# A change to a kernel

A Trainium2 kernel in Tile for eight cores. Each change is traced through the code before it is run; then its result is given, and at the end why.

## The inputs

From the reference program:

~~~python
D_MODEL = 2048
BATCH = 1
SEQ = 256
DEPTH = 1
GRID_W = 64
MEM_LEN = 256
Q_BLOCK = 128
ROPE_THETA = 10000.0
A_HEADS = 8
A_KV_HEADS = 2
A_GROUP = A_HEADS // A_KV_HEADS
A_HEAD_DIM = 128
A_WIDTH = A_HEADS * A_HEAD_DIM
B_HEADS = 8
B_Q_RANK = 512
B_KV_RANK = 512
B_NOPE = 128
B_ROPE = 64
B_V = 128
B_WIDTH = B_HEADS * B_V
MIX_WIDTH = A_WIDTH + B_WIDTH
COLS_QA = A_HEADS * A_HEAD_DIM
COLS_KA = A_KV_HEADS * A_HEAD_DIM
COLS_VA = A_KV_HEADS * A_HEAD_DIM
COLS_CQ = B_Q_RANK
COLS_CKV = B_KV_RANK
COLS_KR = B_ROPE
IN_COLS = COLS_QA + COLS_KA + COLS_VA + COLS_CQ + COLS_CKV + COLS_KR
SPLITS = (COLS_QA,
          COLS_QA + COLS_KA,
          COLS_QA + COLS_KA + COLS_VA,
          COLS_QA + COLS_KA + COLS_VA + COLS_CQ,
          COLS_QA + COLS_KA + COLS_VA + COLS_CQ + COLS_CKV)
MEM_HEADS = 4
MEM_HEAD_DIM = 128
MEM_WIDTH = MEM_HEADS * MEM_HEAD_DIM
D_FF = 4 * D_MODEL
ALPHA = (2.0 * DEPTH) ** 0.25
BETA = (8.0 * DEPTH) ** -0.25
LN_EPS = 1e-5
def setup_float32(seed: int = 0) -> dict:
    key = jax.random.key(0)
    ks = jax.random.split(key, 24)
    f32 = jnp.float32
    def w(k, fan_in, fan_out, scale=1.0):
        return jax.random.normal(k, (DEPTH, fan_in, fan_out), f32) * (fan_in ** -0.5) * scale
    def gain(k, n):
        return 1.0 + 0.02 * jax.random.normal(k, (DEPTH, n), f32)
    def bias(k, n):
        return 0.02 * jax.random.normal(k, (DEPTH, n), f32)
    return {
        "x": jax.random.normal(ks[0], (BATCH, SEQ, D_MODEL), f32),
        "mem": jax.random.normal(ks[1], (BATCH, MEM_LEN, D_MODEL), f32),
        "w_in": w(ks[2], D_MODEL, IN_COLS),
        "g_qa": gain(ks[3], A_HEAD_DIM),
        "g_ka": gain(ks[4], A_HEAD_DIM),
        "g_cq": gain(ks[5], B_Q_RANK),
        "w_uq": w(ks[6], B_Q_RANK, B_HEADS * (B_NOPE + B_ROPE)),
        "g_ckv": gain(ks[7], B_KV_RANK),
        "w_ukv": w(ks[8], B_KV_RANK, B_HEADS * (B_NOPE + B_V)),
        "w_out": w(ks[9], MIX_WIDTH, D_MODEL, BETA),
        "ln1_g": gain(ks[10], D_MODEL),
        "ln1_b": bias(ks[11], D_MODEL),
        "mem_ln_g": gain(ks[12], D_MODEL),
        "mem_ln_b": bias(ks[13], D_MODEL),
        "w_q_mem": w(ks[14], D_MODEL, MEM_WIDTH),
        "w_kv_mem": w(ks[15], D_MODEL, 2 * MEM_WIDTH),
        "w_o_mem": w(ks[16], MEM_WIDTH, D_MODEL, BETA),
        "ln2_g": gain(ks[17], D_MODEL),
        "ln2_b": bias(ks[18], D_MODEL),
        "w_mlp_in": w(ks[19], D_MODEL, D_FF, BETA),
        "w_mlp_out": w(ks[20], D_FF, D_MODEL, BETA),
        "ln3_g": gain(ks[21], D_MODEL),
        "ln3_b": bias(ks[22], D_MODEL),
    }
def setup_float32(seed=0):
    import zlib
    import numpy as np
    out = dict(_drawn_inputs(seed))
    spreads = {}
    factors = {'g_qa': 8.0,
     'g_ka': 8.0,
     'g_cq': 8.0,
     'g_ckv': 8.0,
     'ln1_g': 2.848,
     'ln1_b': 2.895,
     'mem_ln_g': 8.0,
     'mem_ln_b': 26.151,
     'ln2_g': 7.607,
     'ln2_b': 7.651,
     'ln3_g': 7.657,
     'ln3_b': 7.822}
    for name, (base, spread) in spreads.items():
        noise = np.random.default_rng([zlib.crc32(name.encode()), seed]).standard_normal(out[name].shape)
        drawn = base * np.exp(spread * noise) if base else spread * noise
        out[name] = __import__('jax').numpy.asarray(drawn.astype(out[name].dtype))
    for name, factor in factors.items():
        out[name] = (out[name] * factor).astype(out[name].dtype)
    return out
def setup_inputs():
    return {k: jnp.asarray(v).astype(jnp.bfloat16) for k, v in setup_float32(0).items()}
~~~

## The kernel

This version passes the check below. Lines that stand in the diff are not repeated here, as marked.

~~~python
import numpy as np
from concourse import mybir, bass
BF = mybir.dt.bfloat16
F32 = mybir.dt.float32
FR = mybir.dt.float32r
F16 = mybir.dt.float16
A = mybir.AluOpType
AF = mybir.ActivationFunctionType
AX = mybir.AxisListType
ALPHA = 2.0 ** 0.25
def input_shard_spec():
    r = ("core_a", "core_b", "hbm")
    return {
        "mem": (None, r, None),
        "w_uq": (None, None, r),
        "w_ukv": (None, None, r),
        "w_kv_mem": (None, None, r),
# ... lines 18 to 50 stand in the diff
    out = outs[0][0]
    import ml_dtypes
    trig_np, cf_np = _consts()
    selj_np = (np.arange(4)[:, None] == np.arange(128)[None] // 32).astype(ml_dtypes.bfloat16)
    selj_d = nc.inline_tensor(selj_np, name="selj_c")
# ... lines 56 to 64 stand in the diff
        def T(shape, dt, name, tag=None, bufs=None):
            kw = {}
            if tag:
                kw["tag"] = tag
            if bufs:
                kw["bufs"] = bufs
# ... lines 71 to 81 stand in the diff
                tc.add_manual_dep(i.ins, pending[0].ins.name, mybir.DependencyInfo(mybir.DependencyClass.Sync, mybir.DependencyReason.DATA), reason="send first")
                pending.clear()
# ... lines 84 to 94 stand in the diff
        def wslice(dst, off, n):
            load(dst, kview(ins["w_in"][0, :, bass.ds(off, n)]))
        wslice(win1[:, 0], pid * 128 + 1536, 128)
        wuq_b = T([128, 4, 256], BF, "wuq_b")
        load(wuq_b[:, :, 0:192], kview(ins["w_uq"][0]))
        wukv_b = T([128, 4, 256], BF, "wukv_b")
        load(wukv_b[:], kview(ins["w_ukv"][0]))
        gv = T([128, 10], BF, "gv")
        with nc.allow_non_contiguous_dma("small vectors"):
            load(gv[:, 2:6], ins["g_cq"][0].rearrange("(k p) -> p k", p=128))
# ... lines 105 to 114 stand in the diff
        g.tensor_copy(ones[:], onesf[:])
# ... lines 116 to 129 stand in the diff
                pe.matmul(p[:], lhsT=w[:, k, :], rhs=xT[:, k, :], start=(k == 0), stop=(k == 15))
# ... lines 131 to 203 stand in the diff
        def up(w, c0, base, name):
            p = psum([128, 256], F32, name)
# ... lines 206 to 262 stand in the diff
            pr = T([128, 2, 256], F16, nm + "pr", "smp", 1)
            for t in range(2):
                v.reciprocal(rs[:, t:t + 1], sm[:, t:t + 1])
                v.tensor_scalar(pr[:, t], e[:, t], rs[:, t:t + 1], None, A.mult)
            return pr
        def attend(pr, vt, oT, nm):
            ptp = psum([128, 2, 256], F16, nm + "ptp")
            for t in range(2):
                for sb in range(2):
                    pe.transpose(ptp[:, sb, t * 128:(t + 1) * 128], pr[:, t, sb * 128:(sb + 1) * 128], idh[:])
            pT = T([128, 2, 256], F16, nm + "pT", "smt", 1)
            v.tensor_copy(pT[:], ptp[:])
            po = psum([128, 256], F32, nm + "po")
            for sb in range(2):
                pe.matmul(po[:], lhsT=vt[:, sb, :], rhs=pT[:, sb, :], start=(sb == 0), stop=(sb == 1))
            s.activation(oT, po[:], AF.Copy)
        def rms_rope(p, gcol, name, full):
            rg = T([128, 256], F32, name + "_g", "rr_g", 1)
            v.tensor_scalar(rg[:], p[:], gvf[:, gcol:gcol + 1], None, A.mult)
            sq = T([128, 256], FR, name + "_sq", "rr_sq", 1)
            s.activation(sq[:], p[:], AF.Square)
            sw = psum([128, 256], F32, name + "_sw")
            pe.matmul(sw[:], lhsT=permf, rhs=rg[:], start=True, stop=True)
            ss = psum([128, 256], F32, name + "_ss")
            if full:
                pe.matmul(ss[:], lhsT=ones[:], rhs=sq[:], start=True, stop=True)
            else:
                for t in range(2):
                    pe.matmul(ss[:, 2 * t:2 * t + 2], lhsT=sq[:, t * 128:(t + 1) * 128], rhs=ones[:, 0:2], start=True, stop=True)
            t1 = T([128, 256], F32, name + "_t1", "rr_t1", 1)
            v.tensor_tensor(t1[:], rg[:], cosa, A.mult)
# ... lines 294 to 310 stand in the diff
        v.tensor_tensor(qA[:], q1[:], q2[:], A.add)
        rqA = T([128, 4], F32, "rqA")
        rstd(rqA[:], qss[:, 0:4], 128.0, 0)
        v.tensor_scalar(rqA[:], rqA[:], 128.0 ** -0.5, None, A.mult)
# ... lines 315 to 337 stand in the diff
            v.scalar_tensor_tensor(nv[:], ms[:, 0:1], ms[:, 0:1], ms[:, 1:2], A.mult, A.subtract)
# ... lines 339 to 436 stand in the diff
                j, m = k // 4, k % 4
# ... lines 438 to 443 stand in the diff
        vm = T([128, 2, 512], F16, "vm")
        pvm = psum([128, 2, 512], F16, "pvm")
# ... lines 446 to 458 stand in the diff
        ppm = psum([128, 2, 128], F16, "ppm")
        for mb in range(2):
# ... lines 461 to 486 stand in the diff
        for h in range(4):
            w = T([128, 2, 2048], BF, f"w2_{h}", "L8", 6)
# ... lines 489 to 513 stand in the diff
        allgather(fin, x3[:])
        ov = out.rearrange("(t r p) (j f) -> j t p r f", t=2, r=8, j=4)
        for j in range(4):
            for t in range(2):
                q0 = 32 * j + 16 * t
                eng = nc.sync if t == 0 else nc.scalar
                eng.dma_start(ov[j, t], fin[q0:q0 + 16])
~~~

## The check

Each version is built for the chip and then run in the instruction-level simulator with its race detector on. The run must end, and the outputs must be finite and agree with the reference within bounds. A version can fail by a data race, a semaphore race, a deadlock, NaN or inf, wrong values, a read of memory that it has not written, or a refusal by the build. The simulator fills memory that was never written with NaN and refuses most reads of bytes that still belong to an earlier tile. Tile gives a tile its slot at its first write; tiles of one tag take their slots in the order in which the code first writes them, while other ready work may be reordered; a deadlock over slots is found when the kernel is built. The race detector takes semaphore waits and drains, with what follows from them, as order. Queue order serves between TensorE's matmuls and transposes, except in the row-tile case below; on another engine it does not order a compute instruction's write after an earlier compute instruction's read, whatever the distance. It also counts as data races, when nothing orders them, two engines on one PSUM bank and 32-partition quadrant, reads included; two matmuls from different row tiles of one tiling mode into one bank and quadrant; and two Pool instructions in which different Q7 cores both read or both write the same 16 partitions, the cores being counted from each operand's start partition. A wait on an engine's compute instruction covers its earlier compute instructions. Most reads of SBUF or PSUM bytes last written under another tensor's name are refused, padding included.

## Change 1, to the kernel above

~~~diff
--- before.py
+++ after.py
@@ -18,33 +18,26 @@
         "w_mlp_in": (None, None, r),
         "w_mlp_out": (None, r, None),
     }
-def _angles(rot):
-    row = np.repeat(np.arange(4, dtype=np.float32), 64)
-    col = np.tile(np.arange(64, dtype=np.float32), 4)
-    q = rot // 4
-    f = (10000.0 ** (-np.arange(q, dtype=np.float32) / q)).astype(np.float32)
-    return np.concatenate([row[:, None] * f, col[:, None] * f], -1).astype(np.float32)
 def _consts():
-    aa = _angles(128).T
-    cosa = np.repeat(np.cos(aa), 2, 0)
-    sina = np.repeat(np.sin(aa), 2, 0)
-    sina[0::2] *= -1
-    ab = _angles(64).T
-    cosb = np.repeat(np.cos(ab), 2, 0)
-    sinb = np.repeat(np.sin(ab), 2, 0)
-    sinb[0::2] *= -1
-    csb = np.concatenate([cosb, sinb], 0)
-    trig = np.concatenate([cosa, sina, csb], 1).astype(np.float32)
+    def table(rot, fn, signed):
+        q = rot // 4
+        f = (10000.0 ** (-np.arange(q, dtype=np.float32) / q)).astype(np.float32)
+        t = np.zeros((rot, 64), np.float32)
+        t[:rot // 2, :4] = np.repeat(fn(np.arange(4, dtype=np.float32)[None] * f[:, None]), 2, 0)
+        t[rot // 2:] = np.repeat(fn(np.arange(64, dtype=np.float32)[None] * f[:, None]), 2, 0)
+        if signed:
+            t[0::2] *= -1
+        return t
+    trig = np.concatenate([table(128, np.cos, False), table(128, np.sin, True),
+                           np.concatenate([table(64, np.cos, False), table(64, np.sin, True)], 0)], 1)
     p = np.arange(128)
     ident = np.eye(128)
     perm = (p[:, None] == (p[None, :] ^ 1)) * 1.0
     dup = ((p[:, None] % 64) == (p[None, :] % 64)) * 1.0
-    blk = ((p[:, None] % 32) == (p[None, :] % 32)) * 0.25
-    cf = np.concatenate([ident, perm, dup, blk], 1).astype(np.float32)
+    blk = ((p[:, None] % 32) == (p[None, :] % 32)) * (1.0 / 2048)
     m = np.arange(32)
     sel = [((p[:, None] % 16) == (m[None, :] % 16)) * ((m[None, :] // 16) == t) for t in range(2)]
-    sel = np.concatenate(sel, 1).astype(np.float32)
-    return trig, np.concatenate([cf, sel], 1)
+    return trig.astype(np.float32), np.concatenate([ident, perm, dup, blk] + sel, 1)
 def kernel(tc, ins, outs):
     nc = tc.nc
     G = [list(range(8))]
@@ -56,9 +49,8 @@
     m = np.arange(32)
     own_np = np.stack([np.concatenate([(np.arange(128)[:, None] == 16 * c + m[None] % 16) * (m[None] // 16 == t) for t in range(2)], 1) for c in range(8)]).astype(ml_dtypes.bfloat16)
     own_d = nc.inline_tensor(own_np.reshape(1024, 64), name="own_c")
-    idb_d = nc.inline_tensor(np.eye(128).astype(ml_dtypes.bfloat16), name="idb_c")
     trig_d = nc.inline_tensor(trig_np, name="trig_c")
-    cf_d = nc.inline_tensor(cf_np, name="cf_c")
+    cf_d = nc.inline_tensor(cf_np.astype(ml_dtypes.bfloat16), name="cf_c")
     v, s, g, pe = nc.vector, nc.scalar, nc.gpsimd, nc.tensor
     nc.scalar.preload_act_table_set("natural_log_exp_and_others")
     with tc.manual_schedule(), tc.tile_pool(name="sb", bufs=1) as P, tc.tile_pool(name="ps", bufs=8, space=bass.MemoryType.PSUM) as PS:
@@ -71,11 +63,10 @@
             return P.tile(shape, dt, name=name, **kw)
         def psum(shape, dt, name):
             return PS.tile(shape, dt, name=name, tag="b")
-        pid = nc.sync.partition_id()
         dma = nc.sync.dma_start
         pending = []
-        def gate(trig):
-            pending[:] = [trig]
+        def gate(inst):
+            pending[:] = [inst]
         def load(dst, src):
             i = dma(dst, src)
             if pending:
@@ -84,11 +75,16 @@
             return i
         def kview(src):
             return src.rearrange("(k p) c -> p k c", p=128)
-        idb = T([128, 128], BF, "idb")
-        load(idb[:], idb_d[:])
+        def xload(q):
+            load(x_sb[:, :, q * 512:(q + 1) * 512], ins["x"][0, :, q * 512:(q + 1) * 512].rearrange("(t p) c -> p t c", p=128))
         x_sb = T([128, 2, 2048], BF, "x_sb", "L8", 6)
-        for q in range(4):
-            load(x_sb[:, :, q * 512:(q + 1) * 512], ins["x"][0, :, q * 512:(q + 1) * 512].rearrange("(t p) c -> p t c", p=128))
+        xload(0)
+        cf = T([128, 576], BF, "cf")
+        load(cf[:], cf_d[:])
+        for q in range(1, 4):
+            xload(q)
+        idb, selb = cf[:, 0:128], cf[:, 512:576]
+        pid = nc.sync.partition_id()
         xT = T([128, 16, 256], BF, "xT", "L8", 6)
         win1 = T([128, 2, 16, 128], BF, "win1", "L8", 6)
         win2 = T([128, 2, 16, 128], BF, "win2", "L8", 6)
@@ -105,10 +101,12 @@
             load(gv[:, 6:10], ins["g_ckv"][0].rearrange("(k p) -> p k", p=128))
             load(gv[:, 0:1], ins["g_qa"][0].rearrange("(p o) -> p o", o=1))
             load(gv[:, 1:2], ins["g_ka"][0].rearrange("(p o) -> p o", o=1))
-        selj = T([4, 128], BF, "selj")
-        load(selj[:], selj_d[:])
-        own = T([128, 64], BF, "own")
-        load(own[:], own_d[bass.ds(pid * 128, 128), :])
+        wkr = T([128, 16, 128], BF, "wkr", "kr4")
+        load(wkr[:, :, 0:64], kview(ins["w_in"][0, :, 2560:2624]))
+        trs = T([128, 192], F32, "trs")
+        load(trs[:], trig_d[:])
+        wz = T([128, 512], BF, "wz")
+        g.memset(wz[:], 0.0)
         onesf = T([128, 128], F32, "onesf")
         g.memset(onesf[:], 1.0)
         ones = T([128, 128], FR, "ones")
@@ -116,14 +114,29 @@
         eps = T([128, 2], F32, "eps")
         g.memset(eps[:, 0:1], 1e-6)
         g.memset(eps[:, 1:2], 1e-5)
+        def warm(n):
+            pw = psum([128, 512], F32, "pw")
+            for _ in range(n):
+                pe.matmul(pw[:], lhsT=wz[:, 0:128], rhs=wz[:], start=True, stop=True)
+        mats = T([128, 512], F32, "mats")
+        g.tensor_copy(mats[:], cf[:, 0:512])
+        idf, permf, dupf, blkf = [mats[:, 128 * i:128 * i + 128] for i in range(4)]
+        idh = T([128, 128], F16, "idh")
+        g.tensor_copy(idh[:], idb)
+        selh = T([128, 64], F16, "selh")
+        g.tensor_copy(selh[:], selb)
+        ida = T([128, 128], F32, "ida")
+        g.tensor_scalar(ida[:], idb, ALPHA, None, A.mult)
+        warm(8)
         for kb in range(4):
             pt = psum([128, 4, 256], BF, "pt_x")
             for k4 in range(4):
                 k = kb * 4 + k4
                 for t in range(2):
-                    pe.transpose(pt[:, k4, t * 128:(t + 1) * 128], x_sb[:, t, k * 128:(k + 1) * 128], idb[:])
+                    pe.transpose(pt[:, k4, t * 128:(t + 1) * 128], x_sb[:, t, k * 128:(k + 1) * 128], idb)
             v.tensor_copy(xT[:, kb * 4:kb * 4 + 2], pt[:, 0:2])
             s.activation(xT[:, kb * 4 + 2:kb * 4 + 4], pt[:, 2:4], AF.Copy)
+        warm(5)
         def projT(w, name):
             p = psum([128, 256], F32, name)
             for k in range(16):
@@ -131,73 +144,81 @@
             return p
         pc = projT(win1[:, 0], "pc")
         c_own = T([128, 256], FR, "c_own")
-        v.tensor_copy(c_own[:], pc[:])
-        px = psum([128, 512], F32, "px")
-        for t in range(2):
-            for j in range(4):
-                pe.matmul(px[32 * j:32 * j + 32, :], lhsT=own[:, 32 * t:32 * t + 32], rhs=x_sb[:, t, j * 512:(j + 1) * 512], start=(t == 0), stop=(t == 1))
-        x_l = T([128, 512], BF, "x_l")
-        s.activation(x_l[:], px[:], AF.Copy)
+        c_done = v.tensor_copy(c_own[:], pc[:])
+        def allgather(dst, src):
+            with tc.collective(replica_groups=G, shared_outs=[dst[:]], sems=1) as cc:
+                cc.remote_dma_broadcast_einops(dst[:], src, remote_sem=cc.sems[0], repeat="R p f -> S p R f")
+                cc.wait_inc(cc.sems[0], 16, acquire=[dst[:]])
         for e in range(2):
             g.tensor_copy(wuq_b[:, :, 192 + e:256:2], wuq_b[:, :, 129 - e:192:2])
+        cT = T([128, 8, 256], FR, "cT", "G8", 2)
+        allgather(cT, c_own[:])
+        for e in range(2):
+            g.tensor_copy(wkr[:, :, 64 + e:128:2], wkr[:, :, 1 - e:64:2])
+        trig = T([128, 3, 4, 64], F32, "trig")
+        def expand(i, p0, p1, rows):
+            src = trs[p0:p1, 64 * i:64 * i + 64]
+            if rows:
+                src = src[:, 0:4].rearrange("p (r o) -> p r o", o=1).to_broadcast([p1 - p0, 4, 64])
+            else:
+                src = src.rearrange("p (o c) -> p o c", o=1).to_broadcast([p1 - p0, 4, 64])
+            g.tensor_copy(trig[p0:p1, i], src)
+        for q in range(4):
+            expand(2, 32 * q, 32 * q + 32, q % 2 == 0)
+        for i in range(2):
+            expand(i, 0, 64, True)
+            expand(i, 64, 128, False)
+        cosa, sina, csb = [trig[:, i].rearrange("p r c -> p (r c)") for i in range(3)]
         gvf = T([128, 10], F32, "gvf")
-        g.tensor_copy(gvf[:], gv[:])
-        cT = T([128, 8, 256], FR, "cT", "G8", 2)
-        with tc.collective(replica_groups=G, shared_outs=[cT[:]], sems=1) as cc:
-            cc.remote_dma_broadcast_einops(cT[:], c_own[:], remote_sem=cc.sems[0], repeat="R p f -> S p R f")
-            trig_c = cc.last_trigger
-            cc.wait_inc(cc.sems[0], 16, acquire=[cT[:]])
+        v.tensor_copy(gvf[:], gv[:])
         wuq = T([128, 4, 256], FR, "wuq")
         wukv = T([128, 4, 256], FR, "wukv")
         for k in range(4):
+            s.activation(wukv[:, k], wukv_b[:, k], AF.Copy, scale=gvf[:, 6 + k:7 + k])
             v.tensor_scalar(wuq[:, k], wuq_b[:, k], gvf[:, 2 + k:3 + k], None, A.mult)
-            s.activation(wukv[:, k], wukv_b[:, k], AF.Copy, scale=gvf[:, 6 + k:7 + k])
-        gate(trig_c)
-        trig = T([128, 768], F32, "trig")
-        cosa, sina, csb = trig[:, 0:256], trig[:, 256:512], trig[:, 512:768]
-        wkr = T([128, 16, 128], BF, "wkr", "kr4")
-        load(wkr[:, :, 0:64], kview(ins["w_in"][0, :, 2560:2624]))
-        load(csb, trig_d[:, 512:768])
-        cf = T([128, 576], F32, "cf")
-        load(cf[:], cf_d[:])
+        gate(c_done)
         grp = pid // 4
         wslice(win2[:, 0], grp * 128 + 1024, 128)
-        load(trig[:, 0:512], trig_d[:, 0:512])
         wslice(win1[:, 1], pid * 128, 128)
         wslice(win2[:, 1], grp * 128 + 1280, 128)
         mem_l = T([128, 512], BF, "mem_l")
         for j in range(4):
             load(mem_l[32 * j:32 * j + 32, :], ins["mem"][0, :, j * 512:(j + 1) * 512])
-        vecs = T([4, 8, 512], BF, "vecs")
+        own = T([128, 64], BF, "own")
+        load(own[:], own_d[bass.ds(pid * 128, 128), :])
+        selj = T([4, 128], BF, "selj")
+        load(selj[:], selj_d[:])
+        vecs = {}
         LNV = ["mem_ln", "ln1", "ln2", "ln3"]
-        for i, nm in enumerate(LNV):
+        def load_vec(i):
+            vecs[i] = T([4, 2, 512], BF, f"vecs{i}", "vecs", 2)
             for e, sfx in enumerate("gb"):
-                load(vecs[:, 2 * i + e, :], ins[nm + "_" + sfx][0].rearrange("(j f) -> j f", j=4))
+                load(vecs[i][:, e, :], ins[LNV[i] + "_" + sfx][0].rearrange("(j f) -> j f", j=4))
         def bcast_ln(i):
-            t_ = T([128, 2, 512], BF, f"lnv{i}")
+            t_ = T([128, 2, 512], BF, f"lnv{i}", "lnv", 2)
             for e in range(2):
                 pb = psum([128, 512], F32, "pb")
-                pe.matmul(pb[:], lhsT=selj[:], rhs=vecs[:, 2 * i + e, :], start=True, stop=True)
+                pe.matmul(pb[:], lhsT=selj[:], rhs=vecs[i][:, e, :], start=True, stop=True)
                 s.activation(t_[:, e], pb[:], AF.Copy)
             return t_
+        load_vec(0)
+        load_vec(1)
         wout = T([128, 2, 2048], BF, "wout")
-        for i in range(2):
-            load(wout[:, 1 - i], ins["w_out"][0, bass.ds(pid * 128 + 1024 * (1 - i), 128), :])
-        wkm = T([128, 16, 128], BF, "wkm")
-        load(wkm[:], kview(ins["w_kv_mem"][0]))
-        for e in range(2):
-            g.tensor_copy(wkr[:, :, 64 + e:128:2], wkr[:, :, 1 - e:64:2])
-        idf = cf[:, 0:128]
-        permf, dupf, blkf = cf[:, 128:256], cf[:, 256:384], cf[:, 384:512]
-        idh = T([128, 128], F16, "idh")
-        g.tensor_copy(idh[:], idf)
-        selb = T([128, 64], BF, "selb")
-        g.tensor_copy(selb[:], cf[:, 512:576])
-        selh = T([128, 64], F16, "selh")
-        g.tensor_copy(selh[:], cf[:, 512:576])
+        for i in (1, 0):
+            load(wout[:, i], ins["w_out"][0, bass.ds(pid * 128 + 1024 * i, 128), :])
+        load_vec(2)
+        load_vec(3)
         def rstd(dst, src, n, ec):
             s.activation(dst, src, AF.Ln, bias=eps[:, ec:ec + 1], scale=1.0 / n)
             s.activation(dst, dst, AF.Exp, scale=-0.5)
+        pkr = projT(wkr, "pkr")
+        krc = T([128, 256], F32, "krc", "c1", 1)
+        v.tensor_tensor(krc[:], pkr[:], csb, A.mult)
+        pkd = psum([128, 256], F32, "pkd")
+        pe.matmul(pkd[:], lhsT=dupf, rhs=krc[:], start=True, stop=True)
+        krd = T([128, 256], FR, "krd")
+        s.activation(krd[:], pkd[:], AF.Copy)
+        warm(6)
         sqc = [T([128, 4, 256], FR, f"sqc{i}", f"pa{i}") for i in range(2)]
         s.activation(sqc[1][:], cT[:, 4:8], AF.Square)
         v.tensor_tensor(sqc[0][:], cT[:, 0:4], cT[:, 0:4], A.mult)
@@ -206,57 +227,48 @@
             for k in range(4):
                 pe.matmul(p[:], lhsT=w[:, k, c0:c0 + 128], rhs=cT[:, base + k, :], start=(k == 0), stop=(k == 3))
             return p
+        def sumsq(sq, name):
+            p = psum([128, 256], F32, name)
+            for k in range(4):
+                pe.matmul(p[:], lhsT=ones[:], rhs=sq[:, k, :], start=(k == 0), stop=(k == 3))
+            return p
+        pkn = up(wukv, 0, 4, "pkn")
         pqn = up(wuq, 0, 0, "pqn")
+        pssk = sumsq(sqc[1], "pssk")
+        pssq = sumsq(sqc[0], "pssq")
         pqr = up(wuq, 128, 0, "pqr")
-        pkn = up(wukv, 0, 4, "pkn")
-        pssk = psum([128, 256], F32, "pssk")
-        for k in range(4):
-            pe.matmul(pssk[:], lhsT=ones[:], rhs=sqc[1][:, k, :], start=(k == 0), stop=(k == 3))
+        pvb = up(wukv, 128, 4, "pvb")
         rkB = T([128, 256], F32, "rkB", "rk", 1)
         rstd(rkB[:], pssk[:], 512.0, 0)
-        pssq = psum([128, 8], F32, "pssq")
-        for i in (1, 0):
-            for t in range(2):
-                for k in range(4):
-                    c0 = i * 4 + 2 * t
-                    pe.matmul(pssq[:, c0:c0 + 2], lhsT=sqc[i][:, k, t * 128:(t + 1) * 128], rhs=ones[:, 0:2], start=(k == 0), stop=(k == 3))
-        rB = T([128, 8], F32, "rB")
-        rstd(rB[:], pssq[:], 512.0, 0)
-        qn = T([128, 256], FR, "qn")
-        v.tensor_copy(qn[:], pqn[:])
+        rqB = T([128, 256], F32, "rqB")
+        rstd(rqB[:], pssq[:], 512.0, 0)
         kn = T([128, 256], FR, "kn")
         v.tensor_tensor(kn[:], pkn[:], rkB[:], A.mult)
+        qn = T([128, 256], FR, "qn")
+        v.tensor_tensor(qn[:], pqn[:], rqB[:], A.mult)
+        csq = T([128, 256], F32, "csq")
+        v.tensor_tensor(csq[:], csb, rqB[:], A.mult)
         qr = T([128, 256], FR, "qr")
-        v.tensor_tensor(qr[:], pqr[:], csb, A.mult)
-        rqB = T([128, 4], F32, "rqB")
-        v.tensor_scalar(rqB[:], rB[:, 0:4], 192.0 ** -0.5, None, A.mult)
-        pkr = projT(wkr, "pkr")
-        krc = T([128, 256], F32, "krc", "c1", 1)
-        v.tensor_tensor(krc[:], pkr[:], csb, A.mult)
-        pvb = psum([128, 2, 128], F32, "pvb")
-        for t in range(2):
-            for k in range(4):
-                pe.matmul(pvb[:, t], lhsT=cT[:, 4 + k, t * 128:(t + 1) * 128], rhs=wukv[:, k, 128:256], start=(k == 0), stop=(k == 3))
-        pkd = psum([128, 256], F32, "pkd")
-        pe.matmul(pkd[:], lhsT=dupf, rhs=krc[:], start=True, stop=True)
-        krd = T([128, 256], FR, "krd")
-        s.activation(krd[:], pkd[:], AF.Copy)
-        vB = T([128, 2, 128], F16, "vB")
-        for t in range(2):
-            s.activation(vB[:, t], pvb[:, t], AF.Copy, scale=rB[:, 4 + 2 * t:5 + 2 * t])
+        v.tensor_tensor(qr[:], pqr[:], csq[:], A.mult)
+        vT = T([128, 256], F16, "vT")
         scB = psum([128, 2, 256], F32, "scB")
         for t in range(2):
             pe.matmul(scB[:, t], lhsT=qn[:, t * 128:(t + 1) * 128], rhs=kn[:], start=True, stop=False)
             pe.matmul(scB[:, t], lhsT=qr[:, t * 128:(t + 1) * 128], rhs=krd[:], start=False, stop=True)
-        def softmax(sc, rq, nm):
+        def softmax(sc, rq, scale, nm, extra=None):
             mx = T([128, 2], F32, nm + "mx")
             v.tensor_reduce(mx[:], sc[:], AX.X, A.max)
             nb = T([128, 2], F32, nm + "nb")
-            v.scalar_tensor_tensor(nb[:], mx[:], -1.0, rq[:, 0:4:2], A.mult, A.mult)
+            if rq is None:
+                v.tensor_scalar(nb[:], mx[:], -scale, None, A.mult)
+            else:
+                v.scalar_tensor_tensor(nb[:], mx[:], -1.0, rq[:, 0:4:2], A.mult, A.mult)
+            if extra is not None:
+                extra()
             e = T([128, 2, 256], F32, nm + "e", "sme", 1)
             sm = T([128, 2], F32, nm + "sm")
             for t in range(2):
-                s.activation(e[:, t], sc[:, t], AF.Exp, bias=nb[:, t:t + 1], scale=rq[:, 2 * t:2 * t + 1], accum_out=sm[:, t:t + 1])
+                s.activation(e[:, t], sc[:, t], AF.Exp, bias=nb[:, t:t + 1], scale=scale if rq is None else rq[:, 2 * t:2 * t + 1], accum_out=sm[:, t:t + 1])
             return e, sm
         def normalise(e, sm, nm):
             rs = T([128, 2], F32, nm + "rs")
@@ -294,17 +306,25 @@
             t2 = T([128, 256], F32, name + "_t2", "rr_t2", 1)
             v.tensor_tensor(t2[:], sw[:], sina, A.mult)
             return t1, t2, ss
-        eB, smB = softmax(scB, rqB, "B")
+        def scale_v():
+            v.tensor_tensor(vT[:], pvb[:], rkB[:], A.mult)
+        eB, smB = softmax(scB, None, 192.0 ** -0.5, "B", scale_v)
+        pvt = psum([128, 2, 128], F16, "pvt")
+        for t in range(2):
+            pe.transpose(pvt[:, t], vT[:, t * 128:(t + 1) * 128], idh[:])
+        vB = T([128, 2, 128], F16, "vB")
+        s.activation(vB[:], pvt[:], AF.Copy)
         pk = projT(win2[:, 0], "pk")
         prB = normalise(eB, smB, "B")
+        oT = T([128, 2, 256], F16, "oT")
+        attend(prB, vB, oT[:, 1], "B")
         k1, k2, kss = rms_rope(pk, 1, "ka", True)
-        oT = T([128, 2, 256], F16, "oT")
         rk = T([128, 256], F32, "rkA", "rk", 1)
         rstd(rk[:], kss[:], 128.0, 0)
-        attend(prB, vB, oT[:, 1], "B")
         v.tensor_tensor(k1[:], k1[:], k2[:], A.add)
         kA = T([128, 256], FR, "kA")
         v.tensor_tensor(kA[:], k1[:], rk[:], A.mult)
+        warm(2)
         pq = projT(win1[:, 1], "pq")
         q1, q2, qss = rms_rope(pq, 0, "qa", False)
         qA = T([128, 256], FR, "qA")
@@ -315,23 +335,28 @@
         scA = psum([128, 2, 256], F32, "scA")
         for t in range(2):
             pe.matmul(scA[:, t], lhsT=qA[:, t * 128:(t + 1) * 128], rhs=kA[:], start=True, stop=True)
-        eA, smA = softmax(scA, rqA, "A")
+        eA, smA = softmax(scA, rqA, None, "A")
         pv = psum([128, 2, 128], F32, "pv")
         for t in range(2):
             for k in range(16):
                 pe.matmul(pv[:, t], lhsT=xT[:, k, t * 128:(t + 1) * 128], rhs=win2[:, 1, k, :], start=(k == 0), stop=(k == 15))
+        px = psum([128, 512], F32, "px")
+        for t in range(2):
+            for j in range(4):
+                pe.matmul(px[32 * j:32 * j + 32, :], lhsT=own[:, 32 * t:32 * t + 32], rhs=x_sb[:, t, j * 512:(j + 1) * 512], start=(t == 0), stop=(t == 1))
         vA = T([128, 2, 128], F16, "vA")
         s.activation(vA[:], pv[:], AF.Copy)
         prA = normalise(eA, smA, "A")
         attend(prA, vA, oT[:, 0], "A")
-        def ln_stats(y, nm):
-            st = T([128, 6], F32, nm + "st")
-            v.bn_stats(st[:], y[:])
-            mv = T([128, 2], F32, nm + "mv")
-            v.bn_aggr(mv[:], st[:])
-            v.scalar_tensor_tensor(mv[:, 1:2], mv[:, 0:1], mv[:, 0:1], mv[:, 1:2], A.mult, A.add)
+        x_l = T([128, 512], F32, "x_l")
+        s.activation(x_l[:], px[:], AF.Copy)
+        def layernorm(y, gb, dst, nm):
+            st = T([128, 2], F32, nm + "st")
+            v.tensor_reduce(st[:, 0:1], y[:], AX.X, A.add)
+            jk = T([128, 512], F32, "junk", "lnn", 1)
+            s.activation(jk[:], y[:], AF.Square, accum_out=st[:, 1:2])
             pm = psum([128, 2], F32, nm + "pm")
-            pe.matmul(pm[:], lhsT=blkf, rhs=mv[:], start=True, stop=True)
+            pe.matmul(pm[:], lhsT=blkf, rhs=st[:], start=True, stop=True)
             ms = T([128, 2], F32, nm + "ms")
             v.tensor_copy(ms[:], pm[:])
             nv = T([128, 1], F32, nm + "nv")
@@ -339,98 +364,93 @@
             r = T([128, 1], F32, nm + "r")
             s.activation(r[:], nv[:], AF.Ln, bias=eps[:, 1:2], scale=-1.0)
             s.activation(r[:], r[:], AF.Exp, scale=-0.5)
-            return ms, r
-        def layernorm(y, gb, dst, nm, eng=None):
-            ms, r = ln_stats(y, nm)
             n = T([128, 512], F32, nm + "n", "lnn", 1)
-            v.tensor_scalar(n[:], y[:], ms[:, 0:1], r[:], A.subtract, A.mult)
-            eng = eng or v
-            eng.tensor_tensor(n[:], n[:], gb[:, 0], A.mult)
-            eng.tensor_tensor(dst, n[:], gb[:, 1], A.add)
-        def transpose4(src, dst, act=False):
-            pt = psum([128, 4, 128], F32, "pt4")
-            for m in range(4):
-                pe.transpose(pt[:, m], src[:, m * 128:(m + 1) * 128], idf)
-            if act:
-                s.activation(dst, pt[:], AF.Copy)
-            else:
-                v.tensor_copy(dst[:, 0:2], pt[:, 0:2])
-                s.activation(dst[:, 2:4], pt[:, 2:4], AF.Copy)
+            v.scalar_tensor_tensor(n[:], y[:], ms[:, 0:1], gb[:, 0], A.subtract, A.mult)
+            return v.scalar_tensor_tensor(dst, n[:], r[:], gb[:, 1], A.mult, A.add)
+        def transpose4(src, dsts):
+            last = None
+            for h in range(2):
+                pt = psum([128, 2, 128], F32, "pt4")
+                for m in range(2):
+                    pe.transpose(pt[:, m], src[:, (2 * h + m) * 128:(2 * h + m + 1) * 128], idf)
+                if h == 0:
+                    v.tensor_copy(dsts[h], pt[:])
+                else:
+                    last = s.activation(dsts[h], pt[:], AF.Copy)
+            return last
         def a2a(src, dst):
             with tc.collective(replica_groups=G, shared_outs=[dst], sems=1) as cc:
                 cc.remote_dma_broadcast_einops(dst, src, remote_sem=cc.sems[0], rearrange="R (S p) f -> S (R p) f")
-                trg = cc.last_trigger
                 cc.wait_inc(cc.sems[0], 16, acquire=[dst])
-            return trg
         def evac(i, dst, src):
             if i % 2 == 0:
-                v.tensor_copy(dst, src)
-            else:
-                s.activation(dst, src, AF.Copy)
-        def allgather(dst, src):
-            with tc.collective(replica_groups=G, shared_outs=[dst[:]], sems=1) as cc:
-                cc.remote_dma_broadcast_einops(dst[:], src, remote_sem=cc.sems[0], repeat="R p f -> S p R f")
-                trg = cc.last_trigger
-                cc.wait_inc(cc.sems[0], 16, acquire=[dst[:]])
-            return trg
+                return v.tensor_copy(dst, src)
+            return s.activation(dst, src, AF.Copy)
+        lnm = bcast_ln(0)
+        mn = T([128, 512], F32, "mn", "yy", 1)
+        layernorm(mem_l, lnm, mn[:], "lm")
+        mT_own = T([128, 4, 128], F16, "mT_own", "xto", 1)
         part = [T([128, 2048], F16, f"part{t}", f"pa{t}") for t in range(2)]
         recv = [T([128, 2048], F16, f"recv{t}", f"rc{t}") for t in range(2)]
-        mn = T([128, 512], F32, "mn", "yy", 1)
-        trgs = []
+        wkm = T([128, 16, 128], BF, "wkm")
+        wqm = [T([128, 8, 512], BF, f"wqm{h}", "L8", 6) for h in range(2)]
+        def load_wqm(h, q):
+            r0 = 1024 * h + 512 * q
+            load(wqm[h][:, 4 * q:4 * q + 4], kview(ins["w_q_mem"][0, r0:r0 + 512]))
         for t in range(2):
             for j in range(4):
                 pp = psum([128, 512], F32, "pp")
                 for i in (1, 0):
                     pe.matmul(pp[:], lhsT=oT[:, i, t * 128:(t + 1) * 128], rhs=wout[:, i, j * 512:(j + 1) * 512], start=(i == 1), stop=(i == 0))
-                evac(j, part[t][:, j * 512:(j + 1) * 512], pp[:])
-            trgs.append(a2a(part[t][:], recv[t][:]))
-        lnm, ln1, ln2, ln3 = [bcast_ln(i) for i in range(4)]
-        layernorm(mem_l, lnm, mn[:], "lm")
-        mT_own = T([128, 4, 128], F16, "mT_own", "xto", 1)
-        transpose4(mn, mT_own[:], act=True)
+                ev = evac(j, part[t][:, j * 512:(j + 1) * 512], pp[:])
+            a2a(part[t][:], recv[t][:])
+            gate(ev)
+            if t == 0:
+                load(wkm[:], kview(ins["w_kv_mem"][0]))
+        mt_done = transpose4(mn, [mT_own[:, 0:2], mT_own[:, 2:4]])
         mT = T([128, 8, 512], F16, "mT", "G8", 2)
-        trg_m = allgather(mT, mT_own[:].rearrange("p a b -> p (a b)"))
-        wqm = [T([128, 8, 512], BF, f"wqm{h}", "L8", 6) for h in range(2)]
-        def load_wqm(h, q):
-            r0 = 1024 * h + 512 * q
-            load(wqm[h][:, 4 * q:4 * q + 4], kview(ins["w_q_mem"][0, r0:r0 + 512]))
-        gate(trgs[0])
+        allgather(mT, mT_own[:].rearrange("p a b -> p (a b)"))
         load_wqm(0, 0)
-        gate(trgs[1])
+        gate(mt_done)
         load_wqm(0, 1)
-        gate(trg_m)
         load_wqm(1, 0)
         load_wqm(1, 1)
-        def reduce_scatter(recv, sel, res, y):
-            pr_ = psum([128, 512], F32, "prs")
+        ln1 = bcast_ln(1)
+        def residual(res, name):
+            pr_ = psum([128, 512], F32, name)
+            pe.matmul(pr_[:], lhsT=ida[:], rhs=res, start=True, stop=False)
+            return pr_
+        def reduce_scatter(pr_, recv, sel):
             for t in range(2):
                 for j in range(4):
-                    pe.matmul(pr_[32 * j:32 * j + 32, :], lhsT=sel[:, 32 * t:32 * t + 32], rhs=recv[t][:, j * 512:(j + 1) * 512], start=(t == 0), stop=(t == 1))
-            v.scalar_tensor_tensor(y, res, ALPHA, pr_[:], A.mult, A.add)
-        y1 = T([128, 512], F32, "y1", "yy", 1)
-        reduce_scatter(recv, selh, x_l[:], y1[:])
+                    pe.matmul(pr_[32 * j:32 * j + 32, :], lhsT=sel[:, 32 * t:32 * t + 32], rhs=recv[t](j), start=False, stop=(t == 1))
+        y1 = residual(x_l[:], "y1")
+        reduce_scatter(y1, [lambda j, r=r: r[:, j * 512:(j + 1) * 512] for r in recv], selh)
         x1 = T([128, 512], F32, "x1")
         layernorm(y1, ln1, x1[:], "l1")
+        x1T = T([128, 4, 128], F16, "x1T")
+        transpose4(x1, [x1T[:, 0:2], x1T[:, 2:4]])
         pkv = psum([128, 256], F32, "pkv")
         mTv = mT[:].rearrange("p r (m j i) -> p m j r i", m=4, j=4)
         for k in range(16):
             pe.matmul(pkv[:], lhsT=wkm[:, k, :], rhs=mTv[:, k % 4, k // 4], start=(k == 0), stop=(k == 15))
         kv_own = T([128, 256], F16, "kv_own")
-        s.activation(kv_own[:], pkv[:], AF.Copy)
+        kv_done = s.activation(kv_own[:], pkv[:], AF.Copy)
         kvT = T([128, 8, 256], F16, "kvT")
-        trg_kv = allgather(kvT, kv_own[:])
-        gate(trg_kv)
+        allgather(kvT, kv_own[:])
+        gate(kv_done)
         wom = []
         for h in range(2):
             w = T([128, 2, 2048], BF, f"wom{h}", "L8", 6)
             load(w[:], kview(ins["w_o_mem"][0, 256 * h:256 * h + 256]))
             wom.append(w)
         w1 = T([128, 16, 1024], BF, "w1")
-        def load_w1(c):
-            load(w1[:, :, 256 * c:256 * c + 256], kview(ins["w_mlp_in"][0, :, 256 * c:256 * c + 256]))
+        w1v = w1[:].rearrange("p (j m) c -> p j m c", j=4)
+        w1s = ins["w_mlp_in"][0].rearrange("(j m p) c -> p j m c", j=4, m=4)
+        def load_w1(m):
+            load(w1v[:, :, m], w1s[:, :, m])
         load_w1(0)
-        x1T = T([128, 4, 128], F16, "x1T", "xto", 1)
-        transpose4(x1, x1T[:])
+        load_w1(1)
         pqm = psum([128, 4, 32], F32, "pqm")
         for h in range(4):
             for k in range(16):
@@ -438,6 +458,8 @@
                 pe.matmul(pqm[:, h], lhsT=wqm[k // 8][:, k % 8, h * 128:(h + 1) * 128], rhs=x1T[:, m, 32 * j:32 * j + 32], start=(k == 0), stop=(k == 15))
         qm = T([128, 4, 32], F16, "qm")
         v.tensor_copy(qm[:], pqm[:])
+        y2 = residual(x1[:], "y2")
+        warm(4)
         psc = psum([128, 256], F32, "psc")
         for h in range(4):
             pe.matmul(psc[32 * h:32 * h + 32, :], lhsT=qm[:, h, :], rhs=kvT[:, h, :], start=True, stop=True)
@@ -446,13 +468,13 @@
         for h in range(4):
             for mb in range(2):
                 pe.transpose(pvm[:, mb, h * 128:(h + 1) * 128], kvT[:, 4 + h, mb * 128:(mb + 1) * 128], idh[:])
-        s.activation(vm[:], pvm[:], AF.Copy)
         mx = T([128, 1], F32, "mmx")
         v.tensor_reduce(mx[:], psc[:], AX.X, A.max)
         v.tensor_scalar(mx[:], mx[:], -(128.0 ** -0.5), None, A.mult)
         em = T([128, 256], F32, "em", "c1", 1)
         sm = T([128, 1], F32, "msm")
         s.activation(em[:], psc[:], AF.Exp, bias=mx[:], scale=128.0 ** -0.5, accum_out=sm[:])
+        s.activation(vm[:], pvm[:], AF.Copy)
         v.reciprocal(sm[:], sm[:])
         pm_ = T([128, 256], F16, "pm_")
         v.tensor_scalar(pm_[:], em[:], sm[:], None, A.mult)
@@ -461,26 +483,25 @@
             pe.transpose(ppm[:, mb], pm_[:, mb * 128:(mb + 1) * 128], idh[:])
         pmT = T([128, 2, 128], F16, "pmT")
         v.tensor_copy(pmT[:], ppm[:])
+        ln2 = bcast_ln(2)
         pom = psum([128, 4, 32], F32, "pom")
         for h in range(4):
             for mb in range(2):
                 pe.matmul(pom[:, h], lhsT=vm[:, mb, h * 128:(h + 1) * 128], rhs=pmT[:, mb, 32 * h:32 * h + 32], start=(mb == 0), stop=(mb == 1))
         om = T([128, 4, 32], F16, "om")
         v.tensor_copy(om[:], pom[:])
-        pxa = psum([128, 512], F32, "pxa")
         for h in range(4):
             for j in range(4):
-                pe.matmul(pxa[32 * j:32 * j + 32, :], lhsT=om[:, h, :], rhs=wom[h // 2][:, h % 2, j * 512:(j + 1) * 512], start=(h == 0), stop=(h == 3))
-        y2 = T([128, 512], F32, "y2", "yy", 1)
-        v.scalar_tensor_tensor(y2[:], x1[:], ALPHA, pxa[:], A.mult, A.add)
+                pe.matmul(y2[32 * j:32 * j + 32, :], lhsT=om[:, h, :], rhs=wom[h // 2][:, h % 2, j * 512:(j + 1) * 512], start=False, stop=(h == 3))
         x2 = T([128, 512], F32, "x2")
         layernorm(y2, ln2, x2[:], "l2")
-        x2T_own = T([128, 4, 128], BF, "x2T_own", "xto", 1)
-        transpose4(x2, x2T_own[:])
-        x2T = T([128, 8, 512], BF, "x2T", "G8", 2)
-        trg_x2 = allgather(x2T, x2T_own[:].rearrange("p a b -> p (a b)"))
-        load_w1(1)
-        gate(trg_x2)
+        x2o = [T([128, 2, 128], BF, f"x2o{h}") for h in range(2)]
+        x2_done = transpose4(x2, [x2o[0][:], x2o[1][:]])
+        x2Tt = T([128, 2, 8, 256], BF, "x2T", "G8", 2)
+        x2T = [x2Tt[:, h] for h in range(2)]
+        for h in range(2):
+            allgather(x2T[h], x2o[h][:].rearrange("p a b -> p (a b)"))
+        gate(x2_done)
         load_w1(2)
         load_w1(3)
         w2 = []
@@ -489,25 +510,38 @@
             load(w[:], kview(ins["w_mlp_out"][0, 256 * h:256 * h + 256]))
             w2.append(w)
         hT = T([128, 8, 256], BF, "hT", "kr4")
-        x2v = x2T[:].rearrange("p r (m j t i) -> p m j t r i", m=4, j=4, t=2)
-        for f in range(8):
-            ph = psum([128, 2, 128], F32, "ph")
-            for k in range(16):
-                pe.matmul(ph[:], lhsT=w1[:, k, f * 128:(f + 1) * 128], rhs=x2v[:, k % 4, k // 4], start=(k == 0), stop=(k == 15))
-            rl = T([128, 256], F32, "rl", "rl", 2)
-            s.activation(rl[:], ph[:].rearrange("p a b -> p (a b)"), AF.Relu)
-            v.tensor_tensor(hT[:, f], rl[:], rl[:], A.mult)
+        x2v = [x2T[h][:].rearrange("p r (m j t i) -> p m j t r i", m=2, j=4, t=2) for h in range(2)]
+        phs = []
+        for h in range(2):
+            for f in range(8):
+                if h == 0:
+                    phs.append(psum([128, 256], F32, "ph"))
+                ph = phs[f]
+                for m in range(2):
+                    for j in range(4):
+                        pe.matmul(ph[:].rearrange("p (t c) -> p t c", t=2), lhsT=w1v[:, j, 2 * h + m, f * 128:(f + 1) * 128], rhs=x2v[h][:, m, j], start=(h == m == j == 0), stop=(h == m == 1 and j == 3))
+                if h == 1:
+                    rl = T([128, 256], F32, "rl", "rl", 2)
+                    s.activation(rl[:], ph[:], AF.Relu)
+                    v.tensor_tensor(hT[:, f], rl[:], rl[:], A.mult)
         part2 = [T([128, 2048], BF, f"partb{t}", f"pa{t}") for t in range(2)]
-        recv2 = [T([128, 2048], BF, f"recvb{t}", f"rc{t}") for t in range(2)]
+        recv2 = [T([128, 2048], BF, "recvb0", "rc0"), None]
+        rb1 = T([128, 2, 1024], BF, "recvb1", "rc1")
+        recv2[1] = [rb1[:, i] for i in range(2)]
+        ln3 = bcast_ln(3)
         for t in range(2):
             for j in range(4):
                 pp = psum([128, 512], F32, "pp2")
                 for f in range(8):
                     pe.matmul(pp[:], lhsT=hT[:, f, t * 128:(t + 1) * 128], rhs=w2[f // 2][:, f % 2, j * 512:(j + 1) * 512], start=(f == 0), stop=(f == 7))
                 evac(j, part2[t][:, j * 512:(j + 1) * 512], pp[:])
-            a2a(part2[t][:], recv2[t][:])
-        y3 = T([128, 512], F32, "y3", "yy", 1)
-        reduce_scatter(recv2, selb, x2[:], y3[:])
+                if t == 0 and j == 3:
+                    a2a(part2[0][:], recv2[0][:])
+                if t == 1 and j % 2 == 1:
+                    a2a(part2[1][:, (j - 1) * 512:(j + 1) * 512], recv2[1][j // 2][:])
+        y3 = residual(x2[:], "y3")
+        warm(3)
+        reduce_scatter(y3, [lambda j: recv2[0][:, j * 512:(j + 1) * 512], lambda j: recv2[1][j // 2][:, (j % 2) * 512:(j % 2 + 1) * 512]], selb)
         x3 = T([128, 512], BF, "x3")
         layernorm(y3, ln3, x3[:], "l3")
         fin = T([128, 8, 512], BF, "fin", "G8", 2)
~~~

### Trace

1. Hunks in order.
- `_consts`: trig table becomes [128,192]; `blk` becomes 1/2048; one constant array, `cf`, in bf16 [128,576].
- Loads: `x_sb` first, then `cf`; `pid` read later; `wkr`, `trs` early; `wz` memset.
- `warm` (PSUM tag "b"); `mats`, `idh`, `selh`, `ida` made by Pool; `idb`, `selb` become views of `cf`.
- `px` moves to after `pv`; `cT` allgather earlier; `expand` fills `trig` by Pool at start partitions 0, 32, 64, 96; gates hang on compute instructions.
- `vecs` per vector (tag "vecs", 2), `lnv` (2).
- B branch: `rqB` [128,256], `csq`, `vT`, `pvt`; `softmax` gets `scale`, `extra`.
- `layernorm` by sum and Square; `transpose4` in two banks; `residual` seeds PSUM with `ida`.
- `w1` by m; `x2T` in two halves; eight `ph` banks; `recv2[1]` halves.

2. Is the compressed trig table right? For rot 128, q = 32, f has 32 values, `np.repeat(..., 2, 0)` gives 64 rows; rows 0-63 hold the four row angles, rows 64-127 the 64 column angles. Token = 64r + c, and `expand` with `rows` broadcasts [p,4,1] over c, else [p,1,64] over r. For csb, blocks 0, 32, 64, 96 alternate rows and columns, matching rot 64 (32+32, cosine then sine). Signs sit on even rows as before. Values agree, and only written `trs` columns are read.

3. Are bf16 constants exact? 0, 1 and 2^-11 are. `blkf` sums 4 partitions of 512 values: 1/2048 gives the mean and mean square. `nv` = mean² − mean square, then Ln with `scale=-1.0` and eps. `n` = (y − mean)·g, then ·r + b. Equivalent to the old form.

4. B branch. `sumsq` with `ones` gives the column sum on every partition, so `rqB` scales `pqn` per token; `csq` = csb·rqB does it for `pqr`. Softmax then uses 192^-0.5 in both `nb` and Exp. `vT` = `pvb`·`rkB` is [dv, token]; two fp16 transposes into `pvt` F16 restore [token, dv]. Each instruction has at most one PSUM tensor input. `rkB`'s last read is in `scale_v`, before `rkA` takes the "rk" slot.

5. `residual`: one `start=True` matmul with `ida` covers 128 partitions × 512 columns, so the bits are set in all four quadrants; the later `start=False` column tiles 32j add. By the Trainium skill's account of PSUM, `first_mm` clears only its own bank and quadrants, so intervening work in other banks does not disturb `y2`. The last t or h carries stop. Sound.

6. `ph`: eight tiles, eight banks. h=0, f=0: start at m=j=0. h=0, f=7 takes the eighth bank. h=1, f=0 adds into bank 0 and stops at m=1, j=3; Relu frees it. No other PSUM tile is first written between; `ln3`'s `pb` follows. `x2v` splits 256 = 2·4·2·16, and k = (j, 2h+m) matches `w1v`. No slot cycle here.

7. "vecs" has two slots, yet `load_vec(2)` is coded before `bcast_ln(0)` reads `vecs0`. Is that a cycle? SP stops at `vecs2` until the two `pb` matmuls of `bcast_ln(0)`. These need `selj`, `vecs0` and the earlier PE work, all of whose loads (`win1`, `win2` and `own` among them) precede on SP. `vecs3` waits for `bcast_ln(1)`, coded after the `pp` loop and `transpose4(mn)`; no load issued after `vecs3` is needed by these, since `wkm` and `wqm` are first read later. The PE reaches no receive of `recv` or `mT` before `bcast_ln(1)`. No cycle in queue terms; what `manual_schedule` does beyond this is not printed.

8. L8: `x_sb`, `xT`, `win1`, `win2`, `wqm0`, `wqm1` fill six; `wom0` follows `px`, the last read of `x_sb`. "lnv": `ln2` takes `lnm`'s slot, `ln3` takes `ln1`'s, both read earlier. "lnn": `junk` is finished before `n`.

9. Layernorm now has VectorE and ScalarE both reading bank y. The two reads fall in one tile and one bank, a pair Tile serialises. `warm` writes only its own tile from zeroed `wz`; nothing reads it.

10. Pool. `expand(2, 32, 64, False)` is `g.tensor_copy(trig[p0:p1, i], src)` with both operands starting at 32. Counting cores from the operand's start, core 0 reads `trs` 32-47 and writes `trig` 32-47; core 1 takes 48-63. Then `expand(0, 0, 64, True)` starts at 0: its core 2 reads `trs` 32-47 and writes `trig` 32-47, core 3 takes 48-63. Different cores thus both read and both write the same 16 partitions. Likewise `expand(0, 64, 128, False)` has core 2 on 96-111, where `expand(2, 96, 128, False)` had core 0.

11. Does a wait separate them? The writes go to different `i`, the reads to different columns, so no data dependency asks for one. The wait on the `trs` load names a DMA, not Pool. The Trainium skill states that consecutive Pool instructions are not a barrier between Q7 cores; each starts its share of the next when its own is done. No printed line puts a semaphore or drain between the `expand` calls. The preceding full-height `wkr` copies (core 2 on 32-47) meet core 0 of `expand(2, 32, 64, ...)` the same way. The passing code's printed Pool instructions all start at partition 0, so this exposure is new.

12. Remaining: `recv2[1]` halves are [128,1024] with matching sources; `x2o` pairs match `x2T` halves. `ida` is a legal one-source Pool operation on SBUF. Space shrinks in `vecs` and `lnv` and grows by a few KiB elsewhere.

13. Weighing: arithmetic, PSUM groups and slots hold. The `expand` copies at offset start partitions meet the check's Pool rule without an order, early in the kernel. The doubt is whether the builder adds a Pool wait of its own. A data race is the forecast.

Verdict before the run: it fails with a data race (chance of passing: 40 in 100).

### Result

The version passed the check.

## Why change 1 passed

A near version was refused by the build:

~~~text
ValueError: Not enough space for pool "sb" with 227.59375 kb per partition, max_allocated=0 in MemoryType.SB. There was 207.8740234375 kb per partition left
Pool allocated at kernel.py:56
~~~

From that version to this one:

~~~diff
--- before.py
+++ after.py
@@ -189,14 +189,15 @@
         selj = T([4, 128], BF, "selj")
         load(selj[:], selj_d[:])
-        vecs = T([4, 8, 512], BF, "vecs")
+        vecs = {}
         LNV = ["mem_ln", "ln1", "ln2", "ln3"]
         def load_vec(i):
+            vecs[i] = T([4, 2, 512], BF, f"vecs{i}", "vecs", 2)
             for e, sfx in enumerate("gb"):
-                load(vecs[:, 2 * i + e, :], ins[LNV[i] + "_" + sfx][0].rearrange("(j f) -> j f", j=4))
+                load(vecs[i][:, e, :], ins[LNV[i] + "_" + sfx][0].rearrange("(j f) -> j f", j=4))
         def bcast_ln(i):
-            t_ = T([128, 2, 512], BF, f"lnv{i}")
+            t_ = T([128, 2, 512], BF, f"lnv{i}", "lnv", 2)
             for e in range(2):
                 pb = psum([128, 512], F32, "pb")
-                pe.matmul(pb[:], lhsT=selj[:], rhs=vecs[:, 2 * i + e, :], start=True, stop=True)
+                pe.matmul(pb[:], lhsT=selj[:], rhs=vecs[i][:, e, :], start=True, stop=True)
                 s.activation(t_[:, e], pb[:], AF.Copy)
             return t_
@@ -353,5 +354,5 @@
             st = T([128, 2], F32, nm + "st")
             v.tensor_reduce(st[:, 0:1], y[:], AX.X, A.add)
-            jk = T([128, 512], F32, "junk", "junk", 1)
+            jk = T([128, 512], F32, "junk", "lnn", 1)
             s.activation(jk[:], y[:], AF.Square, accum_out=st[:, 1:2])
             pm = psum([128, 2], F32, nm + "pm")
@@ -497,5 +498,6 @@
         x2o = [T([128, 2, 128], BF, f"x2o{h}") for h in range(2)]
         x2_done = transpose4(x2, [x2o[0][:], x2o[1][:]])
-        x2T = [T([128, 8, 256], BF, f"x2T{h}") for h in range(2)]
+        x2Tt = T([128, 2, 8, 256], BF, "x2T", "G8", 2)
+        x2T = [x2Tt[:, h] for h in range(2)]
         for h in range(2):
             allgather(x2T[h], x2o[h][:].rearrange("p a b -> p (a b)"))
@@ -524,5 +526,7 @@
                     v.tensor_tensor(hT[:, f], rl[:], rl[:], A.mult)
         part2 = [T([128, 2048], BF, f"partb{t}", f"pa{t}") for t in range(2)]
-        recv2 = [T([128, 2048], BF, "recvb0", "rc0"), [T([128, 1024], BF, f"recvb1{i}") for i in range(2)]]
+        recv2 = [T([128, 2048], BF, "recvb0", "rc0"), None]
+        rb1 = T([128, 2, 1024], BF, "recvb1", "rc1")
+        recv2[1] = [rb1[:, i] for i in range(2)]
         ln3 = bcast_ln(3)
         for t in range(2):
~~~

The tightest place is SBUF space. The near version asked for 227.59375 kb per partition where 207.8740234375 kb were left, so the pool was refused. The lines that differ take 22 KiB off:

- `"vecs", 2` replaces an 8 KiB tile by two 2 KiB slots, saving 4.
- `"lnv", 2` replaces four 2 KiB tiles by two slots, saving 4.
- `junk` moves into tag "lnn", saving 2.
- `x2Tt` takes a "G8" slot, which `cT` already makes 8 KiB, saving 8.
- `rb1` takes the 4 KiB "rc1" slot, saving 4.

That leaves 205.59375, about 2.28 kb inside the limit. The deciding rules come from the message and from the pool's sharing of slots by tag.

Sharing must not overwrite live bytes. `x2Tt` follows `cT` and `mT` in "G8" and so reuses a slot that one of them held. A peer's x2 push depends, through `recv`, on this core's `part`, which follows every read of `cT`, and, through `kvT`, on this core's `kv_own`, which follows every read of `mT`. The `recvb1` pushes depend on this core's x2, which follows the reads of `recv1`.

The Pool `expand` copies do meet on partitions through different cores. The pass means that this checker found them ordered; the wait is likely Tile's, since Tile supplies the semaphores, though no printed line shows it.

On a chip. No chip run of this version is shown, and a pass in the simulator leaves that open.

The trace in hindsight. Steps 11 and 13 went wrong. Step 10 holds: different cores do meet on the same 16 partitions. But step 11 took "No printed line puts a semaphore or drain between the `expand` calls" as a sign that none existed. In a kernel whose semaphores Tile generates, absence from the source shows nothing about these Pool copies. Step 11 also argued from disjoint bytes and never asked whether Tile handles the Pool hazard. Step 13 named that doubt and still forecast a race.

Step 12 said that space "grows by a few KiB elsewhere" without a sum, though the margin is only about 2.28 kb. Adding each tag's largest tile times its `bufs` would have shown how close it is. No step followed `x2Tt` in "G8" or `rb1` in "rc1", the reuses that remote pushes write. The chain from `part` to the peers' x2, and from x2 to `part2`, closes them in the printed code. Step 7's "vecs" and step 8's "lnv" and "lnn" findings hold.

To carry over. When a change adds many tiles near the SBUF limit, sum the slots by tag, and for each slot reused by a remote push trace what orders the peer's send after the last local read of the old tile. In a Tile kernel, a missing explicit wait between Pool copies is not evidence that the built program has none.
